# A change to a kernel

A Trainium2 kernel in Tile. Each change is traced through the code before it is run; then its result is given, and at the end why.

## The inputs

From the reference program:

~~~python
D_MODEL = 1024
BATCH = 1
SEQ = 256
DEPTH = 2
HEAD_DIM = 64
MIX_WIDTH = D_MODEL
DIFF_WIDTH = MIX_WIDTH // 2
DIFF_HEADS = DIFF_WIDTH // (2 * HEAD_DIM)
SWA_WIDTH = MIX_WIDTH - DIFF_WIDTH
SWA_Q_HEADS = SWA_WIDTH // HEAD_DIM
SWA_KV_HEADS = 2
SWA_GROUP = SWA_Q_HEADS // SWA_KV_HEADS
WINDOW = 128
BLOCK = 128
D_FF = ((8 * D_MODEL // 3 + 127) // 128) * 128
ROPE_THETA = 10000.0
ALPHA = (2.0 * DEPTH) ** 0.25
BETA = (8.0 * DEPTH) ** -0.25
LN_EPS = 1e-5
RMS_EPS = 1e-5
DQ = DIFF_HEADS * 2 * HEAD_DIM
DK = DIFF_HEADS * 2 * HEAD_DIM
DV = DIFF_HEADS * 2 * HEAD_DIM
SQ = SWA_Q_HEADS * HEAD_DIM
SK = SWA_KV_HEADS * HEAD_DIM
SV = SWA_KV_HEADS * HEAD_DIM
IN_COLS = DQ + DK + DV + SQ + SK + SV
CHUNK = 64
D_A = D_MODEL // 2
S5_H = 16
S5_G = D_A // S5_H
S5_P = 64
DT_MIN = 1e-3
DT_MAX = 1e-1
D_B = D_MODEL - D_A
POOL_WINDOWS = (2, 4, 8, 16)
POOL_GROUPS = len(POOL_WINDOWS)
POOL_C = D_B // POOL_GROUPS
SB_HEADS = 16
SB_HEAD_DIM = D_MODEL // SB_HEADS
TOP_K = 2
def setup_inputs(seed=0):
    out = dict(first_inputs(seed))
    for name, value in second_inputs(seed + 1).items():
        if name != "x":
            out[name + "_2"] = value
    return out
def setup_inputs(seed=0):
    import zlib
    import numpy as np
    out = dict(_drawn_inputs(seed))
    spreads = {}
    factors = {'swa_sink': 8.0,
     's5_lambda_re_2': 8.0,
     's5_b_im_2': 2.894,
     's5_c_re_2': 2.69,
     's5_c_im_2': 3.368,
     'ln_ffn_g_2': 3.963}
    for name, (base, spread) in spreads.items():
        noise = np.random.default_rng([zlib.crc32(name.encode()), seed]).standard_normal(out[name].shape)
        drawn = base * np.exp(spread * noise) if base else spread * noise
        out[name] = jnp.asarray(drawn.astype(out[name].dtype))
    for name, factor in factors.items():
        out[name] = (out[name] * factor).astype(out[name].dtype)
    return out
~~~

## The kernel

This version passes the check below. Parts that the changes do not touch are left out, as marked.

~~~python
import math
from contextlib import ExitStack
import concourse.bass as bass
import concourse.tile as tile
from concourse import mybir
from concourse._compat import with_exitstack
F32 = mybir.dt.float32
F32R = mybir.dt.float32r
BF16 = mybir.dt.bfloat16
I32 = mybir.dt.int32
AF = mybir.ActivationFunctionType
ALU = mybir.AluOpType
AX = mybir.AxisListType
PSUM = bass.MemoryType.PSUM
P = 128
# ... lines 16 to 27 left out
class Ring:
# ... lines 29 to 31 left out
        self.tiles = []
# ... lines 33 to 39 left out
    def pump(self):
        while len(self.tiles) < len(self.loads):
            i = len(self.tiles)
            for q in self.pools:
                while q[2] and q[2][0] in self.done:
                    q[2].pop(0)
# ... lines 46 to 63 left out
class K:
    def __init__(self, ctx, tc, I, consts, out):
        self.tc, self.nc, self.I, self.out = tc, tc.nc, I, out
# ... lines 67 to 70 left out
        self.ua = self.pool(ctx, "ua")
        self.rp = self.pool(ctx, "rp", side="right")
        self.ps = self.pool(ctx, "ps", space=PSUM)
# ... lines 74 to 77 left out
        self.pre = []
# ... lines 79 to 83 left out
    def bank(self, tag="w"):
        return self.ps.tile([P, 512], F32, tag=tag, name="bank_" + tag, bufs=4)
# ... lines 86 to 97 left out
        nc, I, cp = self.nc, self.I, self.cp
# ... lines 99 to 123 left out
    def warm_up(self, n):
        if n == 2:
            self.zeros = self.sp.tile([P, 512], F32, tag="qs", name="zeros", bufs=3)
# ... lines 127 to 130 left out
    def half_consts(self):
        t = self.cp.tile([P, 6, P], BF16, name="hconsts")
        m = self.sp.tile([P, 4, P], F32, tag="qs", name="masks", bufs=3)
# ... lines 134 to 137 left out
    def transposes_in(self, x, tt, between=None):
        nc = self.nc
        for b in range(2):
# ... lines 141 to 149 left out
            if between is not None:
                between = between()
    def plain_transposes_in(self, x, tt, between=None, act=False):
        for b in range(2):
# ... lines 154 to 162 left out
            if between is not None:
                between = between()
# ... lines 165 to 174 left out
    def layer_norm(self, acc, half, row, transposed=True, src=None, done=None, mid=None, xT=None,
                   store=None, over=None):
        nc, x = self.nc, self.x
        V, G = nc.vector, nc.gpsimd
# ... lines 179 to 183 left out
        turn = self.plain_transposes_in if transposed == "plain" else self.transposes_in
# ... lines 185 to 192 left out
        hc = [slice(0, 512), slice(512, 1024)]
        def resid(tt, hs=(0, 1)):
# ... lines 195 to 218 left out
        def scale(tt, between=None):
            for h in range(2):
                if h == 1 and between is not None:
                    between()
# ... lines 223 to 226 left out
        if over is not None:
# ... lines 228 to 236 left out
            if over[4] is not None:
                def between():
# ... lines 239 to 241 left out
                turn(x, 0, between)
                resid(1, (1,))
                stats(1)
            else:
# ... lines 246 to 248 left out
                turn(x, 0, rest, act=True)
                done(0)
                scale(1)
                turn(x, 1)
# ... lines 253 to 257 left out
            done(1, lambda: turn(x, 1))
# ... lines 259 to 268 left out
        if transposed:
            turn(x, 0)
# ... lines 271 to 273 left out
        if transposed:
            turn(x, 1)
        if done is not None:
            done(1)
    def colunit(self, parts, lo_engs=None):
# ... lines 279 to 281 left out
        for i, (sel, src) in enumerate(parts):
# ... lines 283 to 308 left out
    def rowunit(self, src, lo_eng=None, tiles=None, copy=None):
        hi, lo = tiles or [self.sp.tile([P, D], F32R, tag=t, name=t, bufs=2) for t in ("rh", "rl")]
        (copy or self.nc.scalar.copy)(hi, src)
        if isinstance(lo_eng, tuple):
            for e, c in zip(lo_eng, (slice(0, 512), slice(512, 1024))):
# ... lines 314 to 324 left out
    def T(self, acc, st, unit, first, last, tts=(0, 1), hs=(0, 1)):
        sh, sl = st
        hi, lo = unit
        mm = self.nc.tensor.matmul
        for tt in tts:
            a, b = sh[:, tt * P:(tt + 1) * P], sl[:, tt * P:(tt + 1) * P]
            for h in hs:
                cols = slice(512 * h, 512 * h + 512)
                mm(acc[tt][h], a, hi[:, cols], start=first, stop=False)
                mm(acc[tt][h], a, lo[:, cols], start=False, stop=False)
                mm(acc[tt][h], b, hi[:, cols], start=False, stop=last)
# ... lines 336 to 339 left out
        src = lambda c0, n: w_in[:, c0:c0 + n].rearrange("(k p) c -> p k c", p=P)
# ... lines 341 to 361 left out
    def proj_T(self, out, unit, tt, between=None):
        hi, lo = unit
        mm = self.nc.tensor.matmul
        sl = slice(tt * P, tt * P + P)
        for b in range(2):
            for i, x in enumerate((self.xh, self.xl)):
                for k in range(4 * b, 4 * b + 4):
                    mm(out, x[:, k, sl], hi[:, :, k, :], start=(i == k == 0), stop=False)
        if between is not None:
            between()
        for k in range(8):
            mm(out, self.xh[:, k, sl], lo[:, :, k, :], start=False, stop=(k == 7))
    def T_skew(self, acc, sts, units, first, last):
        n = len(units)
        for tt in range(2):
# ... lines 377 to 379 left out
    def ffn_cols(self, i, lo_engs=None, fine=False):
# ... lines 381 to 383 left out
        (ig, G), (iu, U) = self.fch
        cs = slice(hf * P, hf * P + P)
        ks = (slice(0, 4), slice(4, 8)) if fine else (slice(0, 8),)
# ... lines 387 to 402 left out
    def ffn_pre(self):
        def first():
            self.pre = [self.ffn_cols(0, (self.nc.vector, self.nc.gpsimd), True)]
        def second():
            self.pre.append(self.ffn_cols(1, (self.nc.vector, self.nc.gpsimd), True))
        return first, second
    def plain_pre(self):
        def first():
            self.pre = [self.plain_unit((self.nc.vector, self.nc.gpsimd))]
        def second():
            self.pre.append(self.plain_unit((self.nc.vector, self.nc.gpsimd)))
        return first, second
    def head(self, j, between=None):
# ... lines 416 to 418 left out
        self.proj_T(b, self.pre[j], 0, between)
        self.hb.append(b)
    def ffn(self, row, next_pre, hooks={}):
        nc = self.nc
        sp = self.sp
        acc = None
        rows = {}
        queue = []
        new_g = lambda: sp.tile([P, 2, 256], F32R, tag="rt", name="gg", bufs=3)
        new_s = lambda: sp.tile([P, 2, 256], F32, tag="qs", name="sg", bufs=3)
# ... lines 429 to 431 left out
        def down(last=False):
            nonlocal acc
            i, gg = queue.pop(0)
            if acc is None:
                acc = self.new_acc()
            self.T(acc, (gg[:, 0], gg[:, 1]), rows.pop(i), i == 0, last)
            if i + 2 < NF:
                rows[i + 2] = self.ffn_rows(i + 2)
        u = list(self.pre)
        g2 = [new_g() for _ in range(2)]
        tok = {}
        def proj(j, tt):
            b = self.bank()[:, :256]
            self.proj_T(b, u[j], tt)
            return b
        def head(j, tt, b=None):
# ... lines 448 to 454 left out
        def head_tr(j, tt):
            b = self.bank()[:, :P]
            nc.tensor.transpose(b, tok.pop((j, tt)), self.ident)
            split_g(g2[j], slice(tt * P, tt * P + P), b)
# ... lines 459 to 470 left out
        for i in range(2, NF - 1):
# ... lines 472 to 483 left out
            split_g(gg, slice(0, 256), g)
# ... lines 485 to 491 left out
        _, gg = queue.pop()
        before, last = rows.pop(NF - 2), rows.pop(NF - 1)
# ... lines 494 to 529 left out
        self.layer_norm(acc, True, row() if callable(row) else row, done=self.head,
                        over=(no, over1, over2, over3, over4, over5))
# ... lines 532 to 574 left out
        nc, I, cp = self.nc, self.I, self.cp
# ... lines 576 to 588 left out
        nc, G, cp = self.nc, self.nc.gpsimd, self.cp
# ... lines 590 to 630 left out
    def plain_unit(self, lo_engs=None):
# ... lines 632 to 635 left out
        else:
            u = self.colunit([(lambda t, m=m, k=k: t[:, m, k], W[:, m, k])
                              for k in (slice(0, 4), slice(4, 8)) for m in range(2)], lo_engs)
# ... lines 639 to 643 left out
        V, G = self.nc.vector, self.nc.gpsimd
# ... lines 645 to 652 left out
    def mixer_pre(self):
        def first():
            self.pre = [self.plain_unit((self.nc.vector, self.nc.gpsimd))]
        def second():
            self.pre.append(self.sq_unit(0))
# ... lines 658 to 669 left out
    def proj_out(self, b):
        qs = self.sp.tile([P, 2, 256], F32, tag="qs", name="qs", bufs=3)
        self.nc.scalar.copy(qs.rearrange("p m t -> p (m t)"), b)
        return qs
    def rope(self, qs, dst, cos, sin):
# ... lines 675 to 677 left out
        nc.tensor.matmul(rb, self.rotT, qs[:, :m].rearrange("p m t -> p (m t)"), start=True, stop=True)
        t = self.sp.tile([P, 2, 256], F32, tag="rt", name="rt", bufs=3)
        bc = lambda a: a[:, None, :].to_broadcast([P, m, 256])
        nc.gpsimd.tensor_mul(dst, qs[:, :m], bc(cos))
        nc.vector.tensor_mul(t[:, :m], rb.rearrange("p (m t) -> p m t", m=m), bc(sin))
# ... lines 683 to 693 left out
    def swa_scores(self, b):
        nc = self.nc
        outs = [self.bank("acc").rearrange("p (q k) -> p q k", q=2) for _ in range(2)]
        for qt in range(2):
            for kv, sv in enumerate(outs):
                rows = slice(64 * kv, 64 * kv + 64)
# ... lines 700 to 707 left out
        V = nc.vector
# ... lines 709 to 722 left out
    def swa_av(self, b, pts):
        nc = self.nc
        o = self.bank()[:, :256]
        for kb in range(2):
            for kv in range(2):
                cols = slice(64 * kv, 64 * kv + 64)
# ... lines 729 to 732 left out
    def diff_scores(self, h):
        nc = self.nc
        outs = [self.bank("acc").rearrange("p (q k) -> p q k", q=2) for _ in range(2)]
        for qt in range(2):
            for c, sv in enumerate(outs):
                rows = slice(64 * c, 64 * c + 64)
# ... lines 739 to 743 left out
        V = nc.vector
        ps = []
# ... lines 746 to 755 left out
        V.scalar_tensor_tensor(s1, s1, self.neglam[l], s0, op0=ALU.mult, op1=ALU.mult)
# ... lines 757 to 760 left out
    def mixer(self, l, row, next_pre):
# ... lines 762 to 769 left out
        ukv, u0 = self.pre
        GV = (nc.gpsimd, nc.vector)
        qs = lambda: self.sp.tile([P, 2, 256], F32, tag="qs", name="qs", bufs=3)
        tok = {}
        def by_token(j, tt):
            if tt == 0:
                b = self.hb[j]
            else:
                b = self.bank()[:, :256]
                self.proj_T(b, self.pre[j], tt)
# ... lines 780 to 787 left out
        def tr(j, tt, bank):
            t = tok.pop((j, tt))
            for m in range(2 if j else 1):
                nc.tensor.transpose(bank[:, m * 256 + tt * P:m * 256 + tt * P + P], t[:, m * P:m * P + P], self.ident)
        def dvproj(c, unit):
            b = self.bank()
            for tt in range(2):
                self.proj_T(b[:, 256 * tt:256 * tt + 256], unit, tt)
# ... lines 796 to 808 left out
        qkv = qs()
# ... lines 810 to 812 left out
        q0 = qs()
# ... lines 814 to 827 left out
        T_[0] = trs(A_.pop(0))
# ... lines 829 to 832 left out
        self.swa_av(0, T_.pop(0))
        T_[1] = trs(A_.pop(1))
# ... lines 835 to 839 left out
        self.swa_av(1, T_.pop(1))
        T_[2] = trs(A_.pop(2))
# ... lines 842 to 844 left out
        r0 = next(g1)
        dvproj(1, v1)
        self.swa_av(2, T_.pop(2))
        T_[3] = trs(A_.pop(3))
        DA[2] = self.diff_soft(l, 2, self.diff_scores(2))
        DT[0] = self.at_T(DA.pop(0), "pT")
        self.swa_av(3, T_.pop(3))
        DS[3] = self.diff_scores(3)
        r1 = next(g1)
        o = [self.bank() for _ in range(2)]
        def av(h):
            aT = DT.pop(h)
# ... lines 857 to 863 left out
        DT[1] = self.at_T(DA.pop(1), "pT")
        av(0)
        DA[3] = self.diff_soft(l, 3, DS.pop(3))
        self.yl = self.wk.tile([P, 4, 256], F32R, tag="dq", name="yl2")
        av(1)
        DT[2] = self.at_T(DA.pop(2), "pT")
        acc = self.new_acc()
        first(0, r0)
        g2 = self.rows_units()
        r2 = next(g2)
        nc.scalar.preload_act_table_set("silu_and_others")
        av(2)
        DT[3] = self.at_T(DA.pop(3), "pT")
        first(1, r1)
        d01 = self.ring.take()
        pre = [self.in_steps(next_pre[0])]
        pre[0]("copy")
        pre[0]("sub", 0.75, nc.gpsimd)
        r3 = next(g2)
# ... lines 883 to 885 left out
        for qt in range(2):
            ms = self.sm(4, "ms")
            jk = self.wk.tile([P, 512], F32, tag="on", name="on", bufs=2)
# ... lines 889 to 894 left out
            else:
                junk = self.wk.tile([P, P], BF16, tag="onj", name="onj")
                nc.vector.tensor_mul(j4, o4, dsc[:, :, None].to_broadcast([P, 4, P]))
# ... lines 898 to 908 left out
        pre[0]("sub", 1, nc.gpsimd)
        pre[0]("free")
        norm = lambda qt: nc.vector.tensor_mul(*jks[qt], rss[qt][:, :, None].to_broadcast([P, 4, P]))
# ... lines 912 to 915 left out
        def third(tt, hs=(0, 1)):
# ... lines 917 to 933 left out
        pre.append(self.in_steps(next_pre[1]))
# ... lines 935 to 947 left out
        pre[1]("copy")
        pre[1]("sub", 0.5, nc.gpsimd)
# ... lines 950 to 958 left out
        def over3():
            pre[1]("sub", 1, nc.gpsimd)
            pre[1]("free")
        no = lambda: None
        self.layer_norm(acc, False, row, done=self.head, over=(no, over1, over2, over3, over4, no))
# ... lines 964 to 984 left out
    def s5_alloc(self, pool, bp):
        t = lambda shape, name: pool.tile(shape, F32, name=name)
        self.tc_, self.ts_ = (t([P, 16, 64], n) for n in ("s5c", "s5s"))
        self.mt_ = t([P, 4, 4, 64], "s5m")
        self.bp = bp
        bt = [self.s5_b(b, [P, 2, 4, P], f"BT{b}") for b in range(4)]
        self.BT = [[bt[b][:, c] for b in range(4)] for c in range(2)]
# ... lines 992 to 998 left out
        nc, I = self.nc, self.I
# ... lines 1000 to 1013 left out
    def s5_params(self, tp):
        nc = self.nc
        R0, Q0, L, b_re, b_im, c_re, c_im = self.s5raw
        V, G = nc.vector, nc.gpsimd
# ... lines 1018 to 1020 left out
        for t in BD + self.KT + [self.mt_[:, :, :, 0:1]]:
            G.memset(t, 0.0)
        V.tensor_copy(L2.rearrange("n (g s) -> n g s", g=2), L[:, :, None].to_broadcast([16, 2, 64]))
# ... lines 1024 to 1048 left out
        for r in range(4):
            V.tensor_copy(self.mt_[:, r, :, 1:], t1[:, r::4, None].to_broadcast([P, 4, 63]))
        V.tensor_mul(t1, sn, sn)
        V.tensor_scalar(t2, t1, -2.0, 1.0, op0=ALU.mult, op1=ALU.add)
        V.scalar_tensor_tensor(w2, sn, 2.0, cs, op0=ALU.mult, op1=ALU.mult)
        V.tensor_mul(t1, w2, w2)
        V.tensor_scalar(wc, t1, -2.0, 1.0, op0=ALU.mult, op1=ALU.add)
        V.scalar_tensor_tensor(ws, w2, 2.0, t2, op0=ALU.mult, op1=ALU.mult)
# ... lines 1057 to 1076 left out
        while k < 64:
            for j in range(0, k, 32):
# ... lines 1079 to 1081 left out
                W = lambda w: w[:, :, None].to_broadcast([P, 16, n])
# ... lines 1083 to 1097 left out
        def cmul(dr, di, ar, ai, br, bi, u, v, halves=None):
            V.tensor_mul(u, ar, br)
            V.tensor_mul(v, ai, bi)
            for rows, o in (halves or [(slice(0, P), lambda t: t)]):
# ... lines 1102 to 1104 left out
            for rows, o in (halves or [(slice(0, P), lambda t: t)]):
                V.tensor_add(o(di)[rows], u[rows], v[rows])
        def transposed(dst, src, scale=None):
# ... lines 1108 to 1113 left out
                nc.scalar.mul(dst, pt, scale)
        bc16 = lambda a: a[:, :, None].to_broadcast([P, 16, 16])
        u, v = sm("u", [P, 16, 16]), sm("v", [P, 16, 16])
        bb = [[sm(f"bb{i}{c}", [P, 16, 16]) for c in range(2)] for i in range(2)]
        halves = [(slice(0, 64), lambda t: t[:, :, 0:16]), (slice(64, P), lambda t: t[:, :, 16:32])]
        cmul(*bb[0], bc16(fr), bc16(fi), b_re, b_im, u, v)
        yield
        flat = lambda t: t.rearrange("p n h -> p (n h)")
        cds = [tp.tile([P, 4, 2, 64], F32, tag="cd", name=f"cd{c}", bufs=2) for c in range(2)]
        for cd, src in zip(cds, (c_re, c_im)):
            for g in range(2):
                V.tensor_scalar(cd[:, :, g], src, self.gmask[:, g:g + 1], None, op0=ALU.mult)
        yield
        for c, cd in enumerate(cds):
            transposed(flat(self.CT[0][c]), cd.rearrange("p q g s -> p (q g s)"), -1.0 if c else None)
        yield
        def spread(k):
            b, nb = bb[k % 2], bb[(k + 1) % 2]
            for c in range(2):
                for rows, o in halves:
                    V.tensor_copy(o(BD[c])[rows], b[c][rows])
            if k < 3:
                cmul(*nb, bc16(lbr), bc16(lbi), *b, u, v)
        spread(0)
        yield
        for k in range(4):
            for c in range(2):
                transposed(self.BT[c][3 - k].rearrange("p q s -> p (q s)"), flat(BD[c]))
            if k < 3:
                pt = self.bank()[:, :P].rearrange("p (q o) -> p q o", q=4)
                for n in range(16):
                    q, r = divmod(n, 4)
                    for c in range(2):
                        nc.tensor.matmul(pt[32 * r:32 * r + 32, q, :], BD[c][:, n], self.CT[0][c][:, n],
                                         start=(c == 0), stop=(c == 1))
                spread(k + 1)
                for r in range(4):
                    rows = slice(32 * r, 32 * r + 32)
                    V.tensor_copy(self.KT[k][rows, :, rows], pt[rows])
            yield
        bc32 = lambda a: a[:, :, None].to_broadcast([P, 16, 32])
        u, v = (tp.tile([P, 16, 32], F32, tag="cd", name=n_, bufs=2) for n_ in ("u2", "v2"))
        for k in range(3):
            (cr, nci), (c1r, nc1i) = self.CT[k], self.CT[k + 1]
            V.tensor_mul(u, cr, bc32(lbr))
            V.tensor_mul(v, nci, bc32(lbi))
            V.tensor_add(c1r, u, v)
            V.tensor_mul(u, nci, bc32(lbr))
            V.tensor_mul(v, cr, bc32(lbi))
            V.tensor_sub(nc1i, u, v)
            yield
        while True:
            yield
    def ab_loads(self):
        nc, I = self.nc, self.I
        wi, wo = I["ab_w_in_2"][0], I["ab_w_out_2"][0]
        L = []
        for c in range(4):
            L.append(lambda t, c=c: nc.sync.dma_start(
                t.rearrange("p (k c) -> p k c", k=8),
                wi[:, 256 * c:256 * c + 256].rearrange("(k p) c -> p k c", p=P)))
        rows = lambda u: (lambda t: nc.sync.dma_start(
            t.rearrange("p (r c) -> p r c", r=2), wo[256 * u:256 * u + 256, :].rearrange("(r p) c -> p r c", p=P)))
        L.append(rows(2))
        L.append(lambda t: nc.sync.dma_start(
            t.rearrange("p (k c) -> p k c", k=4), I["s5_w_glu_2"][0].rearrange("(k p) c -> p k c", p=P)))
        L += [rows(3), rows(0), rows(1)]
        return L
    def s5_layer(self, wk, sc, projected, row, head, scanned):
        nc = self.nc
        V, G = nc.vector, nc.gpsimd
        mm = nc.tensor.matmul
        uT = wk.tile([P, 4, 4, 64], F32, tag="uT", name="uT")
        vtok = self.sp.tile([P, 2, 512], F32, tag="rl", name="vtok", bufs=2)
        poolw = self.sp.tile([P, 4, P], F32, tag="rl", name="poolw", bufs=2)
        G.dma_start(poolw, self.I["pool_w_2"][0].rearrange("g c d -> c g d"))
        poolm = [self.sp.tile([P, 2, 384], F32, tag="rh", name="poolm", bufs=2) for _ in range(2)]
        for i, t in enumerate(poolm):
            G.dma_start(t.rearrange("p g c -> p (g c)"), self.consts[:, NC0 + 512 + 768 * i:NC0 + 1280 + 768 * i])
        S = [sc.tile([P, 2, 4, 65], F32, name=f"S{i}") for i in range(4)]
# ... lines 1194 to 1205 stand in the diff
        def u_tr(c, tt):
            t = ut.pop((c, tt))
            b = self.bank()[:, :256]
            for m in range(2):
                nc.tensor.transpose(b[:, m * P:m * P + P], t[:, m * P:m * P + P], self.ident)
            for m in range(2):
                V.tensor_copy(uT[:, 2 * c + m, :, 32 * tt:32 * tt + 32],
                              b[:, m * P:m * P + P].rearrange("p (j b) -> p b j", b=4))
        u_tok(0, 0)
        u_tok(1, 0)
        u_tr(0, 0)
# ... lines 1217 to 1259 stand in the diff
                y = bank[:, q % 2]
                for k in range(3):
                    mm(y[:, k:3], self.KT[k][:, q], uT[:, q, 0:3 - k], start=(k == 0), stop=False)
                for b in range(4):
                    for c in range(2):
                        for r in range(4):
                            n = 4 * q + r
                            s = S[r][:, c, q, b // 3:b // 3 + 64]
                            mm(y[rows_of(r), b], self.CT[(b + 1) % 4][c][:, n], s,
                               start=(b == 3 and c == 0), stop=(b >= 2 and c == 1))
            ybank[h] = bank
        def out_gelu(h):
            qs = (2 * h, 2 * h + 1)
            bank = ybank.pop(h)
            C = math.sqrt(2.0 / math.pi)
            tq = self.sp.tile([P, 2, 256], F32, tag="qs", name="gt", bufs=3)
            ts = [tq[:, i] for i in range(2)]
            for q, t in zip(qs, ts):
                V.scalar_tensor_tensor(yT[:, q], uT[:, q].rearrange("p b j -> p (b j)"), self.dcol[:, q:q + 1],
                                       bank[:, q % 2].rearrange("p b j -> p (b j)"), op0=ALU.mult, op1=ALU.add)
                nc.scalar.activation(t, yT[:, q], AF.Square)
                nc.scalar.activation(t, t, AF.Copy, scale=0.044715 * C, bias=C)
            yield
            for q, t in zip(qs, ts):
                V.tensor_mul(t, t, yT[:, q])
                nc.scalar.activation(t, t, AF.Tanh)
            yield
            for q, t in zip(qs, ts):
                V.scalar_tensor_tensor(yT[:, q], t, 1.0, yT[:, q], op0=ALU.add, op1=ALU.mult)
                nc.scalar.copy(yh[:, q], yT[:, q])
            yield
            for q in qs:
                V.tensor_sub(yl[:, q], yT[:, q], f(yh[:, q]))
            for q in qs:
                G.tensor_scalar(yT[:, q], yT[:, q], 0.25, None, op0=ALU.mult)
            yield
        yT, pT = (self.s5_b(i, [P, 4, 256], n) for i, n in ((0, "yT"), (3, "pT")))
        ph, pl = (self.s5_b(i, [P, 4, 256], n, F32R) for i, n in ((1, "ph"), (2, "pl")))
        def vproj(c, tt):
            b = self.bank("acc")[:, :256]
            self.proj_T(b, vu[c], tt)
            nc.scalar.copy(vtok[:, tt, 256 * c:256 * c + 256], b)
        def pooled(g):
            b = self.bank("acc")[:, :256]
            M = poolm[g // 2][:, g % 2]
            cs = slice(P * g, P * g + P)
            mm(b, vtok[:, 0, cs], M[:, 0:256], start=True, stop=False)
            mm(b[:, P:256], vtok[:, 1, cs], M[:, 256:384], start=False, stop=True)
            nc.scalar.copy(pT[:, g], b)
        def poolproj(g):
            b = self.bank("acc")[:, :256]
            mm(b, poolw[:, g], pT[:, g], start=True, stop=True)
            nc.scalar.activation(ph[:, g], b, AF.Copy, scale=self.pscale[:, g:g + 1])
            pbank[g] = b
        def poolrest(g):
            V.scalar_tensor_tensor(pl[:, g], pbank.pop(g), self.pscale[:, g:g + 1], f(ph[:, g]),
                                   op0=ALU.mult, op1=ALU.subtract)
        acc = None
        def trow(r):
            nonlocal acc
            acc = acc or self.new_acc()
            self.T(acc, (ph[:, r], pl[:, r]), rows.pop(r), r == 0, False)
        rows = {}
        def rowsplit(r, eng):
            if r % 2 == 0:
                rows["W"] = self.ring.take()
            i, W = rows["W"]
# ... lines 1327 to 1359 stand in the diff
        self.ucount = 1
# ... lines 1361 to 1380 stand in the diff
        oh = wk.tile([P, 4, 256], F32R, tag="uT", name="goh")
        ol = self.s5_b(3, [P, 4, 256], "gol", F32R)
        for mp in range(2):
            b = self.bank()
            for m in range(2):
                o = b[:, m * 256:m * 256 + 256]
                for k in range(4):
                    cs = slice((2 * mp + m) * P, (2 * mp + m) * P + P)
                    mm(o, gu[0][:, k, cs], yh[:, k], start=(k == 0), stop=False)
                    mm(o, gu[0][:, k, cs], yl[:, k], start=False, stop=False)
                    mm(o, gu[1][:, k, cs], yh[:, k], start=False, stop=(k == 3))
            th = self.sp.tile([P, 512], F32, tag="qs", name="th", bufs=3)
            nc.scalar.activation(th, b, AF.Tanh, scale=0.25)
            yv = yT[:, 2 * mp:2 * mp + 2]
            V.scalar_tensor_tensor(yv.rearrange("p m t -> p (m t)"), th, 1.0, yv.rearrange("p m t -> p (m t)"),
                                   op0=ALU.add, op1=ALU.mult)
            for m in range(2):
                il = lambda t: t[:, 2 * mp + m].rearrange("p (j b) -> p b j", b=4)
                src = yT[:, 2 * mp + m].rearrange("p (b j) -> p b j", b=4)
                nc.scalar.copy(il(oh), src)
                V.tensor_sub(il(ol), src, f(il(oh)))
            if mp == 0:
                i23, W = self.ring.take()
                units.append(self.rowunit(W[:, 0:D], (V, G), [self.s5_b(t, [P, D], n, F32R)
                                                              for t, n in ((1, "phr"), (2, "plr"))]))
            else:
                un = [t.rearrange("p m k c -> p (m k c)")[:, :D] for t in self.upools[1]()]
                units.append(self.rowunit(W[:, D:2 * D], (V, G), un))
                self.ring.free(i23)
        head.pre()
        def part(q, tt, h):
            self.T(acc, (oh[:, q], ol[:, q]), units[q], False, q == 3, (tt,), (h,))
        for q in range(2):
            for h in range(2):
                part(q, 0, h)
        for h in range(2):
            for q in (2, 3):
                part(q, 0, h)
        def over1():
            for q in range(4):
                for h in range(2):
                    part(q, 1, h)
        no = lambda: None
        self.layer_norm(acc, False, row, "plain", done=head.done,
                        over=(no, over1, no, no, None, no, head.mid))
    def moe_consts(self):
        nc, I, cp = self.nc, self.I, self.cp
        self.rw = cp.tile([P, 8, 16], F32, name="rw")
        nc.gpsimd.dma_start(self.rw, I["router_w_2"].rearrange("(k p) e -> p k e", p=P))
        self.rbias = cp.tile([P, 16], F32, name="rbias")
        nc.gpsimd.dma_start(self.rbias, dram(I["router_bias_2"], 0, [[0, P], [1, 16]]))
    def w13_load(self, l, e, name, kh):
        w = self.I[name][l, e]
        return lambda t: self.nc.sync.dma_start(
            t.rearrange("p (k c) -> p k c", k=4), w.rearrange("(p k) c -> p k c", k=8)[:, 4 * kh:4 * kh + 4])
    def w2_load(self, l, e, fh):
        w = self.I["moe_w2_2"][l, e]
        return lambda t: self.nc.sync.dma_start(
            t.rearrange("p (k c) -> p k c", k=2), w.rearrange("(p k) c -> p k c", k=4)[:, 2 * fh:2 * fh + 2])
    def w2_half_load(self, l, es, h):
        def load(t):
            for i, e in enumerate(es):
                self.nc.sync.dma_start(
                    t[:, D * i:D * i + D].rearrange("p (k c) -> p k c", k=2),
                    self.I["moe_w2_2"][l, e].rearrange("(p k) c -> p k c", k=4)[:, 2:4, 512 * h:512 * h + 512])
        return load
    def pair_loads(self, l, pr, last=False):
        es = (2 * pr, 2 * pr + 1)
        L = [self.w13_load(l, e, n, kh) for n in ("moe_w1_2", "moe_w3_2") for kh in range(2) for e in es]
        if last:
            L += [self.w2_load(l, e, 0) for e in es] + [self.w2_half_load(l, es, h) for h in range(2)]
        else:
            L += [self.w2_load(l, e, fh) for fh in range(2) for e in es]
        return L
    def ple_loads(self, l):
        nc, I = self.nc, self.I
        wp, wg = I["ple_w_proj_2"][l], I["ple_w_gate_2"][l]
        def proj(t):
            nc.sync.dma_start(t[:, :2 * D].rearrange("p (k c) -> p k c", k=2), wp.rearrange("(k p) c -> p k c", p=P))
        return [proj] + [lambda t, c=c: nc.sync.dma_start(
# ... lines 1461 to 1465 left out
        before = {2: ple[2], 3: ple[3], 4: ple[4]}
# ... lines 1467 to 1475 left out
    def moe_head(self, l):
        nc = self.nc
        mm = nc.tensor.matmul
        class H:
# ... lines 1480 to 1484 left out
            def pre(h):
# ... lines 1486 to 1491 left out
            def proj(h, tt, halves=(0, 1)):
# ... lines 1493 to 1497 left out
                for i in halves:
                    c, op = slice(512 * i, 512 * i + 512), self.bank()
                    out.append((c, op))
                    for k in range(2):
                        mm(op, h.pT[:, k, tt * P:tt * P + P], h.pw[:, k, c], start=(k == 0), stop=(k == 1))
# ... lines 1503 to 1510 left out
            def logits(h, tt, ks):
                t = slice(tt * P, tt * P + P)
                for k in ks:
                    mm(h.rb[:, t], self.rw[:, k], self.xT[:, k, t], start=(k == 0), stop=(k == 7))
            def scores(h, tt):
                t = slice(tt * P, tt * P + P)
# ... lines 1517 to 1540 left out
    def route(self, wk):
        nc = self.nc
        V = nc.vector
        t = lambda name, n=32: wk.tile([P, n], F32, name="r_" + name)
        sc, sel = t("sc"), t("sel")
        nc.scalar.copy(sc, self.mh.sb)
        e16 = lambda a: a.rearrange("p (t e) -> p t e", t=2)
        yield
        V.tensor_add(e16(sel), e16(self.mh.sb), self.rbias[:, None, :].to_broadcast([P, 2, 16]))
# ... lines 1550 to 1552 left out
        for i, o in ((0, 0), (1, 3), (2, 5)):
            V.tensor_add(sums[:, :, o:o + 3 - i], v4[:, :, i + 1:], v4[:, :, i:i + 1].to_broadcast([P, 8, 3 - i]))
# ... lines 1555 to 1569 left out
        V.scalar_tensor_tensor(vm.rearrange("p (g e) -> p g e", g=8), og[:, :, None].to_broadcast([P, 8, 4]), -1e30,
# ... lines 1571 to 1578 left out
        mm = nc.tensor.matmul
        mm(pb[:, 0:16], self.lowstrict16, mask[:, 0:16], start=True, stop=True)
        mm(pb[:, 16:32], self.ones16, mask[:, 0:16], start=True, stop=False)
        mm(pb[:, 16:32], self.lowstrict16, mask[:, 16:32], start=False, stop=True)
        mm(pb[:, 32:48], self.ones16, mask[:, 0:16], start=True, stop=False)
        mm(pb[:, 32:48], self.ones16, mask[:, 16:32], start=False, stop=True)
# ... lines 1585 to 1592 left out
        def gates():
            V.tensor_mul(gate, sc, mask)
# ... lines 1595 to 1608 left out
        src = self.x[:, :, k::8]
# ... lines 1610 to 1612 left out
    def gather(self, wk, q, early=None):
        nc = self.nc
        oh = wk.tile([P, 2, 4, 64], F32R, tag="oh", name="oh", bufs=2)
        es = slice(4 * q, 4 * q + 4)
        for tt in range(2):
            nc.vector.tensor_tensor(oh[:, tt], self.iota64[:, None, :].to_broadcast([P, 4, 64]),
                                    self.pos[:, tt, es, None].to_broadcast([P, 4, 64]), op=ALU.is_equal)
# ... lines 1620 to 1642 left out
    def pair_up(self, wk, pr, ga, get):
# ... lines 1644 to 1660 left out
        for tt in range(2):
# ... lines 1662 to 1668 left out
        for e in range(2):
            rows, c = slice(64 * e, 64 * e + 64), 128 + 2 * pr + e
# ... lines 1671 to 1677 left out
    def pair_down(self, wk, up, get, last=False):
# ... lines 1679 to 1685 left out
        def products():
# ... lines 1687 to 1704 left out
            for h in range(2):
                cs = slice(512 * h, 512 * h + 512)
# ... lines 1707 to 1710 left out
    def combine(self, acc, dn, first, last):
        yh, yl, ohT = dn
        for h in range(2):
            for tt in range(2):
                cs = slice(512 * h, 512 * h + 512)
# ... lines 1716 to 1718 left out
    def gate_unit(self, between=None):
        nc = self.nc
        cs = slice(256 * self.gates, 256 * self.gates + 256)
# ... lines 1722 to 1725 left out
        for tt in range(2):
            if tt == 1 and between is not None:
                between()
# ... lines 1729 to 1742 left out
    def moe(self, l, wk, load_row, last=False, done=None, tail=None):
# ... lines 1744 to 1746 left out
        next(steps)
        nc.scalar.preload_act_table_set("silu_and_others")
        rests = [h.proj(1)] if h.fill else [h.proj(0, (1,)), h.proj(1)]
        next(steps)
# ... lines 1751 to 1753 left out
        gate = self.gate_unit(lambda: next(steps))
        next(steps)
        gn = self.gather(wk, 0, early)
        next(gn)
        ga = next(gn)
        gate()
        next(steps)
        acc = None
        up, dn, gn = None, None, None
        for pr in range(9):
# ... lines 1764 to 1770 left out
            if prev is not None:
# ... lines 1772 to 1775 left out
                if gn is not None:
                    next(gn)
                dn = down()
                if gn is not None:
                    ga, gn = next(gn), None
# ... lines 1781 to 1788 left out
    def moe_rest(self, l, wk):
# ... lines 1790 to 1792 left out
        with tc.If(n > 64):
            with tc.For_i(0, 3, 1):
                nc.vector.tensor_scalar(self.pos, self.pos, -64.0, None, op0=ALU.add)
                for pr in range(8):
                    loads = iter(self.pair_loads(l, pr))
                    n_get = [0]
                    def get():
                        t = self.ua.tile([P, 2048], F32, tag=("ch", "cl")[n_get[0] % 2], name="ow")
                        n_get[0] += 1
                        next(loads)(t)
# ... lines 1803 to 1807 left out
                    for tt in range(2):
                        for h in range(2):
                            b = self.bank()
                            cs = slice(512 * h, 512 * h + 512)
# ... lines 1812 to 1829 left out
    def sb_head(self, tt):
# ... lines 1831 to 1854 left out
        self.pre = [None, unit]
# ... lines 1856 to 1860 left out
    def sb_layer(self, wk, sc, projected, row, head, scored):
        nc = self.nc
        V, G = nc.vector, nc.gpsimd
        mm = nc.tensor.matmul
        v = sc.tile([P, 2, D], F32, name="sbv")
        yh = wk.tile([P, 8, 256], F32R, name="sbyh")
        yl = wk.tile([P, 8, 256], F32R, name="sbyl")
        units = self.pre
        def vproj(c, tt):
            b = self.bank()[:, :256]
            self.proj_T(b, units[c], tt)
# ... lines 1872 to 1882 left out
        def qk(unit, scale):
# ... lines 1884 to 1886 left out
            t = sc.tile([P, 2, 256], F32, tag="qk", name="qk", bufs=6)
            nc.scalar.activation(t.rearrange("p m t -> p (m t)"), b, AF.Copy, scale=scale)
            return t
        def scores(q, k, m):
            zs = [self.bank("acc") for _ in range(2)]
            rows = [slice(64 * e, 64 * e + 64) for e in range(2)]
            for e, z in enumerate(zs):
                mm(z[:, 0:256], k[rows[e], m, 0:P], q[rows[e], m, :], start=True, stop=True)
            for e, z in enumerate(zs):
                mm(z[:, 256:384], k[rows[e], m, P:256], q[rows[e], m, P:256], start=False, stop=True,
                   skip_group_check=True)
            As = [sc.tile([P, 384], F32, tag="za", name="za", bufs=3) for _ in range(2)]
            sps = [sc.tile([P, 384], F32, tag="zs", name="zs", bufs=4) for _ in range(2)]
            for z, a, sp in zip(zs, As, sps):
# ... lines 1901 to 1903 left out
                V.scalar_tensor_tensor(sp, z[:, 0:384], 0.0, a, op0=ALU.max, op1=ALU.add)
                d = sp.rearrange("p (b t) -> p b t", b=3)[:, 0:3:2]
                G.tensor_mul(d, d, self.lowstrict[:, None, :].to_broadcast([P, 2, P]))
            return list(zip(zs, sps))
        def weights(z, sp):
            acc = dict(start=False, skip_group_check=True)
            mm(z[:, 0:P], self.ident16, self.cmask, stop=False, **acc)
            mm(z[:, 256:384], self.ident16, self.cmask, stop=False, **acc)
            mm(z[:, 0:384], self.negtri, sp, stop=False, **acc)
            mm(z[:, P:256], self.negones, sp[:, 256:384], stop=True, **acc)
            w = sc.tile([P, 384], F32, tag="zw", name="zw", bufs=4)
            nc.scalar.activation(w, z[:, 0:384], AF.Exp)
            return w
        def av(o, ws, p):
            parts = [(o[64 * e:64 * e + 64], w, slice(P * p + 64 * e, P * p + 64 * e + 64)) for e, w in enumerate(ws)]
            for oe, w, cols in parts:
                mm(oe[:, :], v[:, 0, cols], w[:, 0:256], start=True, stop=False)
            for oe, w, cols in parts:
                mm(oe[:, P:256], v[:, 1, cols], w[:, 256:384], start=False, stop=True)
# ... lines 1923 to 1925 left out
        def step3(p):
            o = self.bank()[:, :256]
            av(o, ws.pop(p), p)
            nc.scalar.copy(yh[:, p, :], o)
            V.tensor_sub(yl[:, p, :], o, f(yh[:, p, :]))
        def advance(n):
            for _ in range(n):
# ... lines 1933 to 1936 left out
                if 1 <= p < 9:
                    ws[p - 1] = [weights(*zp) for zp in zs.pop(p - 1)]
# ... lines 1939 to 1973 left out
        acc = self.new_acc()
# ... lines 1975 to 1985 left out
        head.pre()
# ... lines 1987 to 2001 left out
def build(ctx, tc, I, consts, out):
# ... lines 2003 to 2030 left out
    with ExitStack() as c1:
        ub = k.pool(c1, "ub")
        k.upools = [A, k.unit_pool(ub)]
        k.sp = k.pool(c1, "sp")
        with ExitStack() as cr, ExitStack() as c2:
# ... lines 2036 to 2042 left out
            k.pre = [k.ffn_cols(0, fine=True)]
            k.pre.append(k.ffn_cols(1, fine=True))
# ... lines 2045 to 2054 left out
            step = lambda: next(tables)
# ... lines 2056 to 2062 left out
        s5p = k.pool(c4, "s5p", side="right")
        k.s5_alloc(s5p, k.pool(c1, "s5b"))
        with ExitStack() as c3:
# ... lines 2066 to 2068 left out
            k.ffn(rows(1, 2), k.plain_pre(), {i: lambda: next(steps) for i in range(2, 20)})
        with ExitStack() as c2:
            wk = k.pool(c2, "s5w")
            sc = k.pool(c4, "s5s", side="right")
# ... lines 2073 to 2076 left out
            k.s5_layer(wk, sc, unit_slots(n_moe0), k.load_ln(I["ln_mix_g_2"][0], I["ln_mix_b_2"][0]), k.moe_head(0), scanned)
# ... lines 2078 to 2094 left out
    with ExitStack() as c1:
        k.upools = [A, k.unit_pool(k.pool(c1, "ub2"))]
        k.sp = k.pool(c1, "sps")
# ... lines 2098 to 2100 left out
        sc = k.pool(c5, "sbs", side="right")
# ... lines 2102 to 2104 left out
        k.sb_layer(wk, sc, unit_slots(None), k.load_ln(I["ln_mix_g_2"][1], I["ln_mix_b_2"][1]), k.moe_head(1), scored)
# ... lines 2106 to 2148 left out
def kernel(**inputs):
# ... lines 2150 to 2156 left out
    given = {name: inputs[name] for name in _INS}
# ... lines 2158 to 2171 left out
~~~

## The check

Each version is built for the chip and then run in the instruction-level simulator with its race detector on. The run must end, and the outputs must be finite and agree with the reference within bounds. A version can fail by a data race, a semaphore race, a deadlock, NaN or inf, wrong values, a read of memory that it has not written, or a refusal by the build. The simulator fills memory that was never written with NaN and refuses most reads of bytes that still belong to an earlier tile. Tile gives a tile its slot at its first write; tiles of one tag take their slots in the order in which the code first writes them, while other ready work may be reordered; a deadlock over slots is found when the kernel is built. The race detector takes semaphore waits and drains, with what follows from them, as order. Queue order serves between TensorE's matmuls and transposes, except in the row-tile case below; on another engine it does not order a compute instruction's write after an earlier compute instruction's read, whatever the distance. It also counts as data races, when nothing orders them, two engines on one PSUM bank and 32-partition quadrant, reads included; two matmuls from different row tiles of one tiling mode into one bank and quadrant; and two Pool instructions in which different Q7 cores both read or both write the same 16 partitions, the cores being counted from each operand's start partition. A wait on an engine's compute instruction covers its earlier compute instructions. Most reads of SBUF or PSUM bytes last written under another tensor's name are refused, padding included.

## Change 1, to the kernel above

~~~diff
--- before.py
+++ after.py
@@ -1194,12 +1194,12 @@
         for s in S:
             G.memset(s[:, :, :, 0:1], 0.0)
         ut = {}
-        def u_tok(c, tt):
+        def u_tok(c, tt, between=None):
             if tt == 0:
                 b = self.hb[c]
             else:
                 b = self.bank()[:, :256]
-                self.proj_T(b, self.pre[c], tt)
+                self.proj_T(b, self.pre[c], tt, between)
             t = self.sp.tile([P, 256], F32, tag="qs", name="utok", bufs=3)
             nc.scalar.copy(t, b)
             ut[c, tt] = t
@@ -1217,43 +1217,48 @@
         u_tok(0, 1)
         u_tr(1, 0)
         vu = [self.plain_unit((V, G))]
-        u_tok(1, 1)
-        u_tr(0, 1)
-        u_tr(1, 1)
+        u_tok(1, 1, lambda: u_tr(0, 1))
         vu.append(self.plain_unit((G, V)))
         xb, st, ybank, pbank = {}, {}, {}, {}
         rows_of = lambda r: slice(32 * r, 32 * r + 32)
-        def inputs():
+        def inputs(h):
             for r in range(4):
-                xb[r] = self.bank().rearrange("p (c q j) -> p c q j", q=4, c=2)
-            for q in range(4):
+                xb[r] = self.bank()[:, :256].rearrange("p (c q j) -> p c q j", q=2, c=2)
+            for i in range(2):
+                q = 2 * h + i
                 for c in range(2):
                     for b in range(4):
                         for r in range(4):
-                            mm(xb[r][:, c, q], self.BT[c][b][rows_of(r), q], uT[rows_of(r), q, b],
+                            mm(xb[r][:, c, i], self.BT[c][b][rows_of(r), q], uT[rows_of(r), q, b],
                                start=(b == 0), stop=(b == 3))
-        def turn(src, r):
-            bc = lambda t: t[:, None, r::4, :].to_broadcast([P, 2, 4, 64])
-            p = self.sp.tile([P, 2, 4, 64], F32, tag="rt", name="s5p", bufs=3)
-            q = sc.tile([P, 2, 4, 64], F32, tag="s5q", name="s5q", bufs=2)
+        parts = {}
+        def half_tile(pool, tag, bufs, r):
+            if r % 2 == 0:
+                parts[tag] = pool.tile([P, 2, 2, 2, 64], F32, tag=tag, name=tag + "s", bufs=bufs)
+            return parts[tag][:, r % 2]
+        def turn(src, h, r):
+            bc = lambda t: t[:, None, 8 * h + r:8 * h + 8:4, :].to_broadcast([P, 2, 2, 64])
+            p = half_tile(self.sp, "rt", 3, r)
+            q = half_tile(sc, "s5q", 2, r)
             V.tensor_mul(p, src, bc(self.tc_))
             V.tensor_mul(q, src, bc(self.ts_))
             return p, q
-        def turned_in(r):
-            p, q = turn(xb.pop(r), r)
-            v = st[r] = self.sp.tile([P, 2, 4, 64], F32, tag="qs", name="s5v", bufs=3)
+        def turned_in(h, r):
+            p, q = turn(xb.pop(r), h, r)
+            v = st[r] = half_tile(self.sp, "qs", 3, r)
             G.tensor_add(v[:, 0], p[:, 0], q[:, 1])
             G.tensor_sub(v[:, 1], p[:, 1], q[:, 0])
-        def scan(r):
+        def scan(h, r):
             z = st.pop(r)
+            qs = slice(2 * h, 2 * h + 2)
             for c in range(2):
                 flat = z[:, c].rearrange("p q j -> p (q j)")
-                V.tensor_tensor_scan(flat, self.mt_[:, r].rearrange("p q j -> p (q j)"), flat, 0.0,
+                V.tensor_tensor_scan(flat, self.mt_[:, r, qs].rearrange("p q j -> p (q j)"), flat, 0.0,
                                      op0=ALU.mult, op1=ALU.add)
-            p, q = turn(z, r)
+            p, q = turn(z, h, r)
             s = S[r]
-            G.tensor_sub(s[:, 0, :, 1:], p[:, 0], q[:, 1])
-            G.tensor_add(s[:, 1, :, 1:], p[:, 1], q[:, 0])
+            G.tensor_sub(s[:, 0, qs, 1:], p[:, 0], q[:, 1])
+            G.tensor_add(s[:, 1, qs, 1:], p[:, 1], q[:, 0])
         def outputs(h):
             bank = self.bank().rearrange("p (q b j) -> p q b j", q=2, b=4)
             for q in (2 * h, 2 * h + 1):
@@ -1327,33 +1332,38 @@
             rows[r] = self.rowunit(W[:, r % 2 * D:r % 2 * D + D], eng)
             if r % 2 == 1:
                 self.ring.free(i)
-        inputs()
-        turned_in(0)
+        def scans(h):
+            for r in range(4):
+                turned_in(h, r)
+            for r in range(4):
+                scan(h, r)
+        inputs(0)
+        u_tr(1, 1)
         vproj(0, 0)
-        turned_in(1)
-        scan(0)
+        scans(0)
+        inputs(1)
         vproj(0, 1)
-        turned_in(2)
-        scan(1)
         vproj(1, 0)
         nc.scalar.preload_act_table_set("sigmoid_and_others")
-        turned_in(3)
-        scan(2)
+        scans(1)
+        outputs(0)
         vproj(1, 1)
         projected()
-        scan(3)
         yhl = self.xp.tile([P, 2, 4, 256], F32R, tag="xl", name="gyhl")
         yh, yl = yhl[:, 0], yhl[:, 1]
         for g in range(4):
             pooled(g)
         for g in range(4):
             poolproj(g)
+        ge, ge1 = out_gelu(0), out_gelu(1)
+        next(ge)
         for g in range(4):
             poolrest(g)
-        outputs(0)
+        next(ge)
+        outputs(1)
         head.load(self.sp, "rt", 3)
         rowsplit(0, V)
-        outputs(1)
+        next(ge)
         scanned()
         rowsplit(1, V)
         gi, GW = self.ring.take()
@@ -1361,20 +1371,16 @@
         gu = self.colunit([(lambda t: t.rearrange("p m k c -> p (m k c)"), GW)], (G,))
         self.ring.free(gi)
         gu = [t.rearrange("p m k c -> p (m k c)").rearrange("p (k c) -> p k c", k=4) for t in gu]
-        ge, ge1 = out_gelu(0), out_gelu(1)
-        next(ge)
+        next(ge1)
         trow(0)
         rowsplit(2, V)
+        next(ge)
         next(ge1)
         trow(1)
         rowsplit(3, V)
-        next(ge)
         next(ge1)
-        next(ge)
         next(ge1)
         trow(2)
-        next(ge)
-        next(ge1)
         trow(3)
         g = self.rows_units()
         units = [next(g), next(g)]
~~~

### Trace

1. The diff, hunk by hunk.
 - `u_tok` gains `between`, passed to `proj_T`. This touches one "w" bank and a `utok` tile (tag "qs").
 - `u_tok(1, 1, lambda: u_tr(0, 1))` moves one transpose inside a projection. `u_tr(1, 1)` moves after `inputs(0)`.
 - `inputs(h)` handles q = 2h, 2h+1 into four half-used "w" banks.
 - `half_tile` packs two r values into one tile of tags "rt", "s5q", "qs". `turn`, `turned_in` and `scan` take h.
 - `scans(h)` is new. The schedule of vproj, scans and outputs changes.
 - `ge`/`ge1` are created earlier and their `next` calls are spread differently.

2. `u_tok(1, 1, ...)`. `proj_T` runs 16 matmuls into `b`, calls `between()`, then 8 more. Is the open group in `b` disturbed by the transposes? `u_tr(0, 1)` takes its own `self.bank()`, a full [P, 512] F32 tile, 2 KiB, so another bank. The PSUM page limits the clearing of bits to the written bank. `ut[0, 1]` was set by `u_tok(0, 1)` earlier, so the `pop` succeeds. Both w banks fit in four, since the hb and earlier transpose banks already have all their readers behind them.

3. "qs" slots for `utok`: order (0,0), (1,0), (0,1), (1,1), with 3 slots. The fourth needs (0,0) released, which `u_tr(0, 0)` did in earlier code. Closed.

4. Does `inputs(0)` read any part of `uT` not yet written? It reads `uT[rows_of(r), q, b]` for q = 0, 1, all 64 j. `u_tr(c, tt)` writes q = 2c+m, j = 32tt..32tt+31. Calls (0,0) and (0,1) give q 0, 1 with j 0..63. q 2, 3 come from (1,0) and (1,1), and `u_tr(1, 1)` is written before `inputs(1)`. The late copies touch q 2, 3 only, disjoint from the reads of `inputs(0)`.

5. Bank shapes. `self.bank()[:, :256]` with c=2, q=2 leaves j = 64, and `xb[r][:, c, i]` is [P, 64] at column 128c+64i. For each r, the four b matmuls of one (c, i) end before the next `start=True`, so the clearing of bits hits only finished groups. Bank r receives only row tile r, so no two row tiles share a bank during one half.

6. Slots of "w", the main question: can `u_tr(1, 1)` get a bank? `xb[0..3]` of h=0 hold all four, and their readers, `turned_in(0, r)`, stand later in the code. The transpose bank waits for the release of `xb[0]`. That needs the two `V.tensor_mul` of `turned_in(0, 0)`. Their inputs are `xb[0]`, `tc_`, `ts_`; their outputs are first writes of "rt" and "s5q", not "w". None of their operands comes from `u_tr(1, 1)`. First writes within a tag keep code order, and no tag ties these multiplies to the copies, so these multiplies are ready work and may go ahead of the waiting `tensor_copy` on the Vector engine.

7. Could "qs" close a cycle with step 6? `utok(1,1)` stays until the transposes. `turned_in(0, 0)` and `(0, 2)` take two further "qs" tiles: three in all, exactly `bufs=3`. The multiplies that free `xb` need no "qs" tile anyway; only the Pool adds write `v`. No cycle.

8. Next "w" tiles: transpose bank, `xb[0..3]` of h=1, then outputs(0). The transpose bank takes the first freed slot, and xb h=1 takes those freed by `turned_in(0, 1..3)` and by the transpose copies. outputs(0) needs `turned_in(1, 0)`, written before it in `scans(1)`. A bank once written by row tile 1 may now be written by row tile 0. Between them stands the wait on the Vector read, which itself waited for the earlier matmuls, so that pair is ordered.

9. `half_tile` sizes: 2·2·2·64·4 = 2048 B, equal to the old 2·4·64·4 = 2048 B. There is no growth in any tag. Trips:
 - `turned_in(0, 0)` allocates rtA, s5qA, qsA; r=1 uses index 1 of the same tiles; r=2 allocates B; r=3 its half.
 - `scan(0, 0)` pops `st[0]` (a view of qsA) and allocates rtC, s5qC. s5qC needs s5qA, free after the Pool ops of r=1, which precede it.
 - `scan(0, 2)` allocates rtD, reusing rtA (3 bufs). h=1 repeats. Its first "qs" tile needs `utok(1,1)` or qsA released, and both have their readers earlier.

 Does `parts` mix tags? Its keys are "rt", "s5q", "qs", each renewed at r = 0 and 2 in both `turned_in` and `scan`. Odd r always follows its even partner directly.

10. Indices of `bc`: `8 * h + r:8 * h + 8:4`. h=0 r=0 gives 0, 4; h=0 r=3 gives 3, 7; h=1 r=1 gives 9, 13; h=1 r=3 gives 11, 15. That is n = 4q+r for q = 2h, 2h+1, matching the old `r::4`. Operands are [P, 2, 2, 64] on all sides. Each multiply has one PSUM input at most, which the PSUM page permits; the Pool ops read SBUF only.

11. Scan: `self.mt_[:, r, qs]` is [P, 2, 64], contiguous, and `z[:, c]` is 128 contiguous elements. `self.mt_[:, :, :, 0:1]` was set to 0.0, so the recurrence restarts at q = 2 even when the row begins there. Initial 0.0 serves q = 0 and q = 2. The split changes no value.

12. `S[r]`: h=0 writes `s[:, c, 0:2, 1:]`, h=1 writes 2:4, and column 0 is cleared for all q. outputs(0) reads q 0, 1; outputs(1) reads q 2, 3 after `scans(1)`. Every element read has a writer before it.

13. Aliases of the s5b slots: `yT` and `pT` take the slots of BT0 and BT3, `ph` and `pl` those of BT1 and BT2. `inputs(1)` still reads BT. First writes are `pooled` (pT), `poolproj` (ph), `next(ge)` (yT) and `poolrest` (pl), all after `inputs(1)`. The slot is given at first write, so the early tile() calls do no harm.

14. Generator counts. `ge`: before poolrest, after poolrest, after `rowsplit(0, V)`, after `rowsplit(2, V)` = 4. `ge1`: before `trow(0)`, after `rowsplit(2)`, twice after `rowsplit(3)` = 4. Each has four yields, so every piece runs. `ybank[0]` exists before the first `next(ge)`, and `outputs(1)` precedes the first `next(ge1)`.

15. `yh` lives in tag "xl". Its first write is now the third `next(ge)`; the last printed reader of the old `xl` here is `vproj(1, 1)`, earlier. `oh` in tag "uT" is first written after both generators end, so the `uT` reads at step one of each are before it.

16. "acc" banks: `pbank` holds four from poolproj to poolrest. The `next(ge)` between takes no "acc" bank, and `new_acc` comes at `trow(0)`. "qs" then has gt(0), gt(1) and later `th`, within three.

17. `scanned()` and `projected()` have unseen bodies. `tc_`, `ts_`, `mt_`, `S` and "s5q" have their last uses before `scanned()`. `projected()` still follows the last `proj_T` of this layer.

18. Weighing: values, slots, slices and counts all match. The riskiest new access is the bank of `u_tr(1, 1)`, asked for while the four xb banks are full; `V.tensor_mul(p, src, bc(self.tc_))` and its partner in `turned_in(0, 0)` release one without depending on it. The remaining doubt lies in the left-out callbacks. The forecast is a pass.

Verdict before the run: it passes the check (chance of passing: 85 in 100).

### Result

The version deadlocked.

~~~text
DeadlockException: Deadlock detected!
Tile ring_11356 (needed by I-11357, InstDMACopy from kernel.py::1175) is waiting for a slot of tag 'ch' of pool 'ua' (bufs=1); all of that tag's slots are held by unit_10879.
Tile bank_w_11007 (needed by I-11008, InstMatmult from kernel.py::1210) is waiting for a slot of tag 'w' of pool 'ps' (bufs=4); all of that tag's slots are held by bank_w_10939, bank_w_10940, bank_w_10941, bank_w_10942.
If the tiles on a line above must be live at the same time, raise bufs= for their tag or give some of them another tag.
  line 2174, in kernel: with _tile.TileContext(nc) as tc:
~~~

## Trying a fix

The message's second line is the root: `bank_w_11007`, needed by matmult I-11008, finds its four slots held by banks 10939 to 10942. Those are the four `xb` banks of `inputs(0)`, whose 64 matmuls fill the numbers up to 11006, so 11007 is the bank of `u_tr(1, 1)`. All readers of `xb` stand later, in `scans(0)`. Step 6 let those multiplies overtake the transposes and copies; the build did not do so. The moved `u_tr(1, 1)` set it off. The first line, `ring_11356` waiting for `unit_10879`, is likely a consequence: a value unit whose `vproj` stands behind the stuck transposes. A repair must request the bank after the `xb` readers, yet before `inputs(1)` needs q 2 and 3. Between `scans(0)` and `inputs(1)` both hold, and `inputs(0)` stays early.

~~~diff
--- before.py
+++ after.py
@@ -1339,7 +1339,7 @@
                 scan(h, r)
         inputs(0)
-        u_tr(1, 1)
         vproj(0, 0)
         scans(0)
+        u_tr(1, 1)
         inputs(1)
         vproj(0, 1)
~~~

Every holder of a "w" slot now has its readers written before the next request, so no overtaking is needed. The new cost is in "qs": `utok(1,1)` lives through `scans(0)`, beside its two `s5v` pair tiles, exactly three. The next "qs" tile comes after `u_tr(1, 1)`. The "rt" and "s5q" tiles each wait only for earlier Pool readers. A second fault may hide in the moved gelu steps or left-out callbacks, but their printed slots fit, so a pass is likely. Chance of passing: 84 in 100.

The patched version passed the check.

The run confirms that asking for the transpose bank after `scans(0)` clears the deadlock; the patched version was not run on a chip. It cures the fault, giving up the placement of `u_tr(1, 1)` ahead of the first scans. "must request the bank after the `xb` readers" is too strong: by code order, before `inputs(0)` also fits, though that was not run with this change. "before the next request" is false within `inputs(0)`, and within `u_tok(1, 1, ...)`, where `u_tr(0, 1)` asks for a bank before the copy that reads the projection bank. "each wait only for earlier Pool readers" is too wide as well: the first "rt" tiles of this layer can follow `gg` tiles of the same pool and tag, which TensorE reads. The tiles called `s5v` are now named "qss".

## Why change 1 failed

Two rules come from the message and the check's text: a slot is given at first write, and a cycle over slots is refused while building. Before the change `u_tr(1, 1)` stood ahead of `inputs()`, and the next printed "w" request after the four `xb` banks was in `outputs(0)`, behind all four `turned_in` calls.

On a chip. The build stops while the instructions are being ordered, so no program exists and nothing reaches a chip.

The trace in hindsight. Step 6 found the right place and closed it wrongly: "so these multiplies are ready work and may go ahead of the waiting `tensor_copy`". That turned "may be reordered" into a guarantee. No line or rule showed that the scheduler would issue `turned_in(0, 0)` past the earlier Vector copies, and the patched version, which needs no such overtaking, passed.

Step 7 tested only "qs" and declared "No cycle", without a possible edge from the multiplies back to the copy on the same engine. Step 8 then built on it, handing the transpose bank "the first freed slot", a release that never came. Step 18 ranked this bank as the riskiest access, correctly, but rested the pass on the same permission.

The recounts of slices, tile bytes and generator steps in steps 9, 10 and 14 hold. One remark in step 9 is false but harmless: it says that the keys "rt", "s5q" and "qs" are each renewed "in both `turned_in` and `scan`", yet `scan` calls `half_tile` only through `turn`, so it renews "rt" and "s5q" and never "qs".

To carry over. When a change moves a slot request to a point where the tiles that fill every slot of its tag all still have reads to come, count the live tiles in code order. Do not close the case on later ready work overtaking earlier work before checking that nothing fixes the engine's order, as `tc.manual_schedule()` does.
